# A change to a kernel

A Trainium2 kernel in raw Bass. Each change is traced through the code before it is run; then its result is given, and at the end why.

## The inputs

From the reference program:

~~~python
D_MODEL = 2048
BATCH = 1
SEQ = 256
DEPTH = 2
GRID_W = 64
CTX_LEN = 256
HD = 64
H_A = 8
D_A = H_A * HD
H_B = 12
HKV_B = 4
D_B = H_B * HD
KV_B = HKV_B * HD
H_C = 6
NOPE_C = 128
ROPE_DIM = 64
QK_C = NOPE_C + ROPE_DIM
V_C = 128
D_C = H_C * V_C
Q_LORA = 768
KV_LORA = 512
D_MIX = D_A + D_B + D_C
N_IN = 3 * D_A + D_B + 2 * KV_B + Q_LORA + KV_LORA + ROPE_DIM + D_MIX
NA_ROWS = 8
NA_COLS = 16
SW_WINDOW = 128
SW_BLOCK = 128
Q_BLOCK = 128
ROPE_BASE = 10000.0
ADA_SCALE = 0.5
EPS = 1e-6
NEG_INF = -1e30
DEPTH_2 = 1
N_META = 16
POOL_WIDTH = D_MODEL
POOL_WINDOWS = (2, 4, 8, 16)
N_POOL_GROUPS = len(POOL_WINDOWS)
POOL_GROUP = POOL_WIDTH // N_POOL_GROUPS
CONV_WIDTH = D_MODEL
CONV_K = 3
N_BRANCHES = 2
FFN_HIDDEN = ((8 * D_MODEL // 3 + 255) // 256) * 256
IN_PROJ_WIDTH = POOL_WIDTH + 3 * CONV_WIDTH + N_BRANCHES * D_MODEL
_drawn_inputs = setup_inputs
def setup_inputs(seed=0):
    out = dict(first_inputs(seed))
    for name, value in second_inputs(seed + 1).items():
        if name != "x":
            out[name + "_2"] = value
    return out
def setup_inputs(seed=0):
    import zlib
    import numpy as np
    out = dict(_drawn_inputs(seed))
    spreads = {}
    factors = {'norm_w': 8.0,
     'b_ada': 8.0,
     'qn_a': 8.0,
     'kn_a': 8.0,
     'rpb_a': 8.0,
     'qn_b': 8.0,
     'kn_b': 8.0,
     'sink_b': 8.0,
     'qa_norm': 8.0,
     'kva_norm': 8.0,
     'w_qb': 3.327,
     'qn_c': 8.0,
     'kn_c': 8.0,
     'norm_mix_g_2': 2.993,
     'b_gate_2': 8.0,
     'pool_scale_2': 47.021,
     'norm_ffn_g_2': 20.173,
     'norm_final_g_2': 7.772}
    for name, (base, spread) in spreads.items():
        noise = np.random.default_rng([zlib.crc32(name.encode()), seed]).standard_normal(out[name].shape)
        drawn = base * np.exp(spread * noise) if base else spread * noise
        out[name] = __import__('jax').numpy.asarray(drawn.astype(out[name].dtype))
    for name, factor in factors.items():
        out[name] = (out[name] * factor).astype(out[name].dtype)
    return out
~~~

## The kernel

This version passes the check below. Parts that the changes do not touch are left out, as marked.

~~~python
import concourse.bass as bass
import numpy as np
from concourse import mybir
F32 = mybir.dt.float32
F32R = mybir.dt.float32r
ALU = mybir.AluOpType
ACT = mybir.ActivationFunctionType
AXX = mybir.AxisListType.X
P = 128
D = 2048
DT = D // P
L = 256
DEPTH = 2
HD = 64
H_A, H_B, H_C = 8, 12, 6
# ... lines 16 to 18 left out
GRID_W, NA_COLS, NA_ROWS = 64, 16, 8
SW = 128
META = 16
N2 = META + L
FFN = 5632
FT = FFN // P
# ... lines 25 to 28 left out
CH = 1024
RAW = 4
RING = 3
# ... lines 32 to 43 left out
    at, out = 0, {}
# ... lines 45 to 56 left out
class Sig:
# ... lines 58 to 60 left out
    def up(self, *keys):
        self.n += self.step
        for k in keys:
            self.table[k if isinstance(k, tuple) else (k,)] = self.n
        return self.sem, self.step
    def at(self, *key):
        return self.sem, self.table[key] if Sig.known else 0
    def last(self):
        return self.sem, self.n
class Quiet:
    def then_inc(self, sem, step):
        return self
    def wait_ge(self, sem, n):
        return self
    def emit(self, *args, **kwargs):
        return self
    matmul = transpose = activation = tensor_tensor = tensor_scalar = scalar_tensor_tensor = emit
    tensor_copy = tensor_reduce = tensor_tensor_reduce = reciprocal = memset = dma_start = emit
class Group:
    def __init__(self, kind, layer, index, kt, width, cols, n, x, pieces, source, ready=None):
        self.kind, self.layer, self.index, self.kt, self.width, self.cols = kind, layer, index, kt, width, cols
        self.n, self.x, self.pieces, self.source, self.ready = n, x, pieces, source, ready
# ... lines 83 to 88 stand in the diff
def layer_groups(l):
    qa, ka, va = 0, 512, 1024
    qb, kb, vb = 1536, 2304, 2560
    cq, ckv, kpe, z = 2816, 3584, 4096, 4160
    nq = L if l else 2 * L
    tq, tk = nq // P, 4
# ... lines 95 to 100 left out
    for kind, cols, tt in (("ckv", cols_of(ckv, 512), tk), ("cq0", cols_of(cq, 512), tq),
                           ("cq1", cols_of(cq + 512, 256) + hb[8:], tq),
                           ("kvb", cols_of(kb, 256) + cols_of(vb, 256), tk), ("qb", hb[:8], tq),
                           ("ka", cols_of(ka, 512), tk), ("qa", cols_of(qa, 512), tq),
                           ("va", cols_of(va, 512), tk)):
# ... lines 106 to 116 left out
def tail_groups():
    def span(a):
        return [(a, a + 512)]
    mix, ffn = [], []
# ... lines 121 to 144 left out
        self.kind, self.tile = UNITS[unit]
# ... lines 146 to 161 left out
        self.queue, self.at, self.left = [], 0, {}
# ... lines 163 to 185 left out
        for g, after in zip(groups, groups[1:] + [None]):
# ... lines 187 to 221 left out
def make_plan():
# ... lines 223 to 225 left out
    mix, ffn = tail_groups()
# ... lines 227 to 290 left out
def build(nc, d):
# ... lines 292 to 298 left out
    a_ev, v_ev, p_ev, e_ev = sig("a_ev"), sig("v_ev"), sig("p_ev"), sig("e_ev")
# ... lines 300 to 314 left out
        at = place[0]
# ... lines 316 to 318 left out
    def sb(name, shape, dt, at):
        return nc.alloc_sbuf_tensor_at("sb_" + name, list(shape), dt, offset=at)
# ... lines 321 to 335 left out
    whi = own("whi", [P, RING, CH], F32R)
    whi_f = sb("whi_f", [P, RING, CH], F32, place[0] - 4 * RING * CH)
    wlo = own("wlo", [P, RING, CH], F32R)
    TB = 2048
    block = region(16 * TB * 2 + 32 * TB + 1024 + 12 * TB)
    HB = 16 * TB
    HH = sb("hi", [P, DT, 512], F32R, block)
    HL = sb("lo", [P, DT, 512], F32R, block + HB)
    HF = sb("hi_f", [P, DT, 512], F32, block)
    LF = sb("lo_f", [P, DT, 512], F32, block + HB)
    bias = [sb(f"bias{t}", [P, 9, 256], F32, block + HB + 3 * TB + t * 9 * 1024) for t in range(2)]
    t_at = block + 2 * HB
    T = sb("T", [P, 32, 512], F32, t_at)
    TR = sb("T_r", [P, 32, 512], F32R, t_at)
    VB = sb("vb", [P, 4, 256], F32, t_at + T_VB * TB)
    VA = sb("va", [P, 4, 512], F32, t_at + T_VA * TB)
    VC = sb("vc", [P, 4, 768], F32, block + 6 * TB)
    KP = sb("kp", [P, 4, HD], F32, t_at + 32 * TB)
    s_at = t_at + 32 * TB + 1024
    SC = sb("scr", [P, 12, 512], F32, s_at)
    SR = sb("scr_r", [P, 12, 512], F32R, s_at)
    PB = sb("p", [P, 2, 2, 512], F32, s_at)
    PT0 = sb("pt", [P, 2, 4, 256], F32, s_at + 4 * TB)
    PTC = sb("ptc", [P, 2, 2, 256], F32, s_at + 8 * TB)
    ZB = sb("zb", [P, 2, 512], F32, s_at + 10 * TB)
    NB = DT * N2 * 4
    PH = sb("pooled_hi", [P, DT, N2], F32R, block)
    PL = sb("pooled_lo", [P, DT, N2], F32R, block + NB)
    CHI = sb("conv_hi", [P, DT, N2], F32R, block + 2 * NB)
    CLO = sb("conv_lo", [P, DT, N2], F32R, block + 3 * NB)
    YA = sb("ya", [P, DT, N2], F32, block + 4 * NB)
    G4 = sb("g4", [P, 4, N2], F32, block + 5 * NB)
    FH = sb("ffn_hi", [P, FT, N2], F32R, block)
    FL = sb("ffn_lo", [P, FT, N2], F32R, block + FT * N2 * 4)
    hn_at = block + 2 * FT * N2 * 4
    NH = sb("hn_hi", [P, DT, N2], F32R, hn_at)
    NL = sb("hn_lo", [P, DT, N2], F32R, hn_at + NB)
    t3_at = hn_at + 2 * NB
    res_at = block + 153600 - NB
    assert t3_at + 4 * N2 * 4 <= res_at and block + 5 * NB + 4 * (N2 + 2) * 4 <= hn_at
    RES = sb("res", [P, DT, N2], F32, res_at)
    T2 = sb("tmp2", [P, 8, N2 + 16], F32, block + 3 * NB)
    T3 = sb("tmp3", [P, 4, N2], F32, t3_at)
    T4 = sb("tmp4", [P, 4, N2], F32, hn_at)
    SCALED = sb("scaled", [P, DT, L], F32, hn_at + 4 * N2 * 4)
    CV = sb("cv", [P, 4, N2 + 2], F32, block + 5 * NB)
    PS = nc.alloc_psum_tensor("ps", [P, 8, 512], F32)
# ... lines 383 to 385 left out
    def Pm(name, i, n=1):
        a = PARAM[name][0] + i
        return param[:, a:a + n]
# ... lines 389 to 413 left out
    def parts(g, k):
# ... lines 415 to 419 left out
            return ckv_parts(k)
        if g.x in ("hn", "latent"):
            a = 0 if g.kind == "ffn" else N2 - g.n
            return NH[:, k, a:a + g.n], NL[:, k, a:a + g.n]
        if g.x == "pooled":
# ... lines 425 to 430 stand in the diff
        return whi_f[:, idle_split[t.layer] % RING, 512 * h:512 * h + t.nk]
    idle_split = [next(g.m0 + LEAD for g in pl.groups if g.kind == "wout" and g.layer == l) for l in range(DEPTH)]
    def pt_of(t, h):
        if t.stream:
            return PTC[:, h, :, :]
        if t.layer and t.unit % 2:
            return T[:, T_QA:T_QA + 4, 256:512] if h else T[:, T_QB:T_QB + 4, 256:512]
        return PT0[:, h, :, :]
    def arow_of(g):
        return SC[:, 11, :] if g < ADA_FIRST else HF[:, 15, :]
    ada_opens = {8: 0, 20: 1}
    def ada_bank(g):
# ... lines 443 to 449 stand in the diff
                "kvb": (T_KB, Pm("kn_b", l))}
    heads_at = {"qa": (0, 8), "ka": (0, 8), "qb": (0, 8), "cq1": (256, 4), "kvb": (0, 4)}
    rope_kind = {"qb": 0, "cq1": 0, "kvb": 1}
    def squares_of(tag):
        if tag == "x":
# ... lines 455 to 457 left out
        if tag == 1:
            return T[:, 0, :], [T[:, 2, :], T[:, 3, :]], N2, 3, DT - 4
        if tag == "wo":
            return T2[:, 0, 0:N2], [T2[:, 2, 0:N2], T2[:, 3, 0:N2]], L, 3, DT - 4
# ... lines 462 to 468 left out
    def sync_engine(SP):
        SP.dma_start(param[:, :], d["param"]).then_inc(*param_in.up("in"))
        for n, what in enumerate(pl.loads):
            s = n % RAW
            if n >= RAW:
# ... lines 474 to 476 left out
                else:
                    SP.wait_ge(*lo.at(was[0].id, was[1]))
# ... lines 479 to 488 left out
    def tensor_engine(PE):
        def ada_chunk(g, c, n):
# ... lines 491 to 497 left out
            for j in range(2):
                k = 2 * c + j
                t = 32 * (k % 4)
                mm = PE.matmul(PS[t:t + 32, ada_bank(g), :], cond[:, k, :], raw[:, n % RAW, 512 * j:512 * j + 512],
                               start=k < 4, stop=k >= 12, tile_position=(0, t))
            mm.then_inc(*ada_used.up((g, c)))
        def ada_turn(g):
            PE.wait_ge(*a_ev.at("arow", g))
            for m in range(4):
                mm = PE.matmul(PS[:, ada_bank(g), 2 * m:2 * m + 2], arow_of(g)[:, m * P:(m + 1) * P], C("sum4"),
                               start=True, stop=True)
            mm.then_inc(*e_ev.up(("ada", g)))
        def mean(tag, buf, first, last, *keys):
            n, bank = squares_of(tag)[2:4]
            for t, a, w in token_tiles(n):
                mm = PE.matmul(PS[0:w, bank, t:t + 1], buf[:, a:a + w], C("mean"), start=first and t == 0, stop=last,
                               skip_group_check=True)
            mm.then_inc(*e_ev.up(*keys))
        def rstd_rows(tag):
            n, bank = squares_of(tag)[2:4]
            PE.wait_ge(*v_ev.at("recip", tag))
            for t, a, w in token_tiles(n):
                mm = PE.matmul(PS[:, bank, a:a + w], ssq[0:w, 0, t:t + 1].to_broadcast([w, P]), ident[0:w, 0:w],
                               start=True, stop=True)
            mm.then_inc(*e_ev.up(("rows", tag)))
        def ready(g, k):
# ... lines 524 to 533 left out
            elif g.ready == "pooled":
                PE.wait_ge(*v_ev.at("pooled", 4 * g.index + k))
            elif g.ready in ("conv", "mixed"):
                PE.wait_ge(*v_ev.at(g.ready, k))
            elif g.ready == "ffn":
                PE.wait_ge(*v_ev.at("ffn", k))
        def banks_left(g):
            for e in drains[g.kind]:
                PE.wait_ge(*{"a": a_ev, "v": v_ev, "p": p_ev}[e].at("free", g.id))
# ... lines 543 to 545 left out
        def chunk(g, c):
            m = g.m0 + c
            s = m % RING
            PE.wait_ge(*lo.at(g.id, c))
            if c == 0 and g.starts:
                banks_free(g)
            if c == 0 and g.kind == "wout" and g.index < 2:
                attention_left(g.layer, g.index)
            ks = range(c * g.kpc, min(g.kt, (c + 1) * g.kpc))
            for j, k in enumerate(ks):
                ready(g, k)
                if k == g.kt - 1 and g.after is not None:
# ... lines 558 to 564 stand in the diff
                        xt = slice(P * t, P * t + P)
                        PE.matmul(o, xh[:, xt], wh, start=k == 0, stop=False)
                        PE.matmul(o, xh[:, xt], wl, start=False, stop=False)
                        mm = PE.matmul(o, xl[:, xt], wh, start=False, stop=k == g.kt - 1)
                else:
                    for t in range(g.width // P):
                        o = PS[:, g.base + t, 0:g.n]
                        w = slice(w0 + t * P, w0 + t * P + P)
                        if g.kind == "kpe":
                            PE.matmul(o, whi[:, s, w], xh, start=k == 0, stop=False)
                            mm = PE.matmul(o, whi[:, s, w], xl, start=False, stop=k == g.kt - 1)
                            continue
                        PE.matmul(o, whi[:, s, w], xh, start=k == 0, stop=False)
                        PE.matmul(o, whi[:, s, w], xl, start=False, stop=False)
                        mm = PE.matmul(o, wlo[:, s, w], xh, start=False, stop=k == g.kt - 1)
            mm.then_inc(*used.up((g.id, c), *([("done", g.id)] if c == g.nch - 1 else [])))
        def evac(g, p):
            l = g.layer
            if g.kind == "kpe":
                if p == 0:
                    PE.wait_ge(*a_ev.at("kpt", l))
                    for t in range(4):
                        mm = PE.matmul(PS[:, g.base, t * P:t * P + HD], SC[:, 7, t * P:(t + 1) * P], C("fold"), start=True,
                                       stop=True)
                    mm.then_inc(*e_ev.up(("kpt", l)))
            elif g.kind in X_KINDS and g.kind != "va":
# ... lines 591 to 601 left out
                if g.kind in ("wqb", "wkvb"):
# ... lines 603 to 605 left out
                    mm = PE.transpose(PS[:, b, 2 * P:3 * P], r[:, 0:P], ident)
                else:
                    for i in range(2 if g.kind == "kvb" else 4):
                        mm = PE.transpose(PS[:, b, i * P:i * P + P], q[:, i * P:i * P + P], ident)
                mm.then_inc(*e_ev.up(("pb", *key)))
            elif g.kind in ("wout", "wo", "down"):
# ... lines 612 to 614 left out
                if k == npool:
                    PE.wait_ge(*p_ev.at("sq", tag, npool - 1))
                    PE.wait_ge(*v_ev.at("free", before_last(g).id))
# ... lines 618 to 623 left out
        def attention_left(l, half):
            slots = slots_of(l)
            last = len(slots) - 1
            if half == 0:
                PE.wait_ge(*maxed.at(l, last, 1))
            else:
                PE.wait_ge(*v_copied.at(l, last))
                PE.wait_ge(*a_copied.at(l, last))
                PE.wait_ge(*y_made.at(l, slots[last].unit, slots[last].stream))
                PE.wait_ge(*v_ev.at("ada", 19 if l == 0 else 23))
        def score(l, slots, s):
# ... lines 635 to 643 left out
            half = [slice(64 * h, 64 * h + 64) for h in range(2)]
# ... lines 645 to 658 left out
        def values(l, slots, s):
# ... lines 660 to 666 left out
            if t.kind == "C":
                for h in range(2):
                    a = P * (2 * t.tile + h)
                    for i, kt in enumerate(kts):
                        mm = PE.matmul(PS[:, O_BANK, 256 * h:256 * h + 256], VC[:, kt, a:a + P], pt_of(t, h)[:, i, :],
                                       start=i == 0, stop=i == len(kts) - 1)
            else:
                v, a = (VA, P * t.tile) if t.kind == "A" else (VB, P * (t.tile // 3))
                for i, kt in enumerate(kts):
                    for h in range(2):
                        o = PS[64 * h:64 * h + 64, O_BANK, 256 * t.stream:256 * t.stream + 256]
                        mm = PE.matmul(o, v[:, kt, a + 64 * h:a + 64 * h + 64], pt_of(t, h)[:, i, :], start=i == 0,
                                       stop=i == len(kts) - 1)
            mm.then_inc(*valued.up((l, t.unit, t.stream)))
        def att(l, slots, s):
            if s >= 4 and slots[s - 4].ends_stream:
                values(l, slots, s - 4)
            if 2 <= s < len(slots) + 2:
                t = slots[s - 2]
                for h in range(2):
# ... lines 687 to 689 left out
                    for kt in range(t.nk // P):
                        mm = PE.transpose(PS[:, 4 + h, kt * P:kt * P + P], p_of(t, h)[:, kt * P:kt * P + P], ident)
                    mm.then_inc(*turned.up((l, s - 2, h)))
# ... lines 693 to 724 left out
    O_BANK = 6
# ... lines 726 to 741 left out
    def scalar_engine(AC):
        def split(m):
# ... lines 744 to 750 left out
            if m >= RING:
                was = pl.splits[m - RING]
                AC.wait_ge(*used.at(was[0].id, was[1]))
            AC.activation(whi[:, s, 0:width], raw[:, r, 0:width], ACT.Copy).then_inc(*hi.up((g.id, c)))
        def ada_row(g):
# ... lines 756 to 758 left out
            AC.activation(arow_of(g), PS[:, ada_bank(g), :], ACT.Copy).then_inc(*a_ev.up(("arow", g)))
# ... lines 760 to 771 left out
        def root(tag):
# ... lines 773 to 776 left out
            if rest:
                ins = AC.activation(ssq[0:rest, 0, full:full + 1], PS[0:rest, bank, full:full + 1], ACT.Sqrt,
                                    bias=C("eps", rest))
            ins.then_inc(*a_ev.up(("root", tag)))
        def make_h(l, k):
# ... lines 782 to 785 left out
            for t in range(2):
                c = slice(256 * t, 256 * t + 256)
                ins = AC.activation(SC[:, 3 + i, c], SC[:, 1 + i, c], ACT.Identity, bias=ada[:, 48 * l + k, t:t + 1])
            ins.then_inc(*a_ev.up(("hb", l, k)))
            AC.wait_ge(*a_ev.last())
            if k == 0 and l:
                AC.wait_ge(*used.at("done", layer_last[l - 1].id))
            AC.activation(HH[:, k, :], SC[:, 3 + i, :], ACT.Copy).then_inc(*a_ev.up(("h", l, k)))
        def make_hn(tag, k):
# ... lines 795 to 800 stand in the diff
                AC.wait_ge(*used.at("done", gid))
            if g.kind == "z":
                i = 4 * g.index + p
                if g.index:
                    AC.wait_ge(*z_out[p].at(l, g.index - 1))
                AC.activation(SC[:, 8 + p, 0:g.n], PS[:, g.base + p, 0:g.n], ACT.Silu).then_inc(
                    *a_ev.up(("z", l, i), *([("free", gid)] if p == 3 else [])))
            elif g.kind == "kpe":
                kpe(g, p)
            elif g.kind == "va":
                if p < 4:
                    AC.activation(VA[:, p, :], PS[:, g.base + p, :], ACT.Copy).then_inc(
                        *a_ev.up(("va", l, p), *([("free", gid)] if p == 3 else [])))
            elif g.kind in X_KINDS:
# ... lines 815 to 822 left out
            elif g.kind == "u":
# ... lines 824 to 826 left out
                if k >= 2:
                    AC.wait_ge(*v_ev.at("pooled", k - 2))
                AC.activation(T2[:, 4 * (p % 2), 16 + N2 - g.n:16 + N2], PS[:, g.base + p, 0:g.n], ACT.Copy).then_inc(
                    *a_ev.up(("u", k), *([("free", gid)] if p == 3 else [])))
                AC.wait_ge(*v_ev.at("pool_sum", k))
                AC.activation(PH[:, k, 0:L], T2[:, 4 * (p % 2) + 3, 0:L], ACT.Copy).then_inc(*a_ev.up(("pooled", k)))
            elif g.kind == "gc":
                if g.index:
                    AC.wait_ge(*v_ev.at("conv_read", g.index - 1))
                for m in range(4):
                    ins = AC.activation(CV[:, m, META - 2:N2], PS[:, g.base + m, 0:g.n], ACT.Copy)
# ... lines 838 to 861 stand in the diff
                f = 2 * g.index + p
# ... lines 863 to 871 stand in the diff
            l = g.layer
            if p == 0:
                AC.activation(SC[:, 7, :], PS[:, g.base, :], ACT.Copy).then_inc(*a_ev.up(("kpt", l)))
                AC.wait_ge(*e_ev.at("kpt", l))
            t = p
            AC.activation(SC[:, 5, t * HD:(t + 1) * HD], PS[:, g.base, t * P:t * P + HD], ACT.Copy).then_inc(
                *a_ev.up(("kp", l, t)))
            AC.activation(SC[:, 5, 256 + t * HD:256 + (t + 1) * HD], PS[:, g.base, t * P:t * P + HD], ACT.Square,
                          accum_out=sk[:, t:t + 1]).then_inc(
                *a_ev.up(("sk", l, t), *([("free", g.id)] if t == 3 else [])))
        squared = {}
        def heads(g, p):
            l, nt = g.layer, g.n // P
            if p < nt:
# ... lines 886 to 899 left out
                elif g.kind == "kvb":
                    AC.activation(sq[:, 0:256], src[:, 0:256], ACT.Square).then_inc(*a_ev.up(("sqh", *key)))
                    AC.activation(VB[:, t, :], src[:, 256:512], ACT.Copy).then_inc(*a_ev.up(("read", *key)))
# ... lines 903 to 905 left out
                elif g.kind == "wkvb":
# ... lines 907 to 910 left out
                    AC.activation(VC[:, t, 2 * P * g.index:2 * P * g.index + 2 * P].rearrange("p (h c) -> p h c", c=P),
                                  v[:, :, P:256], ACT.Copy, scale=rq[:, t, 2:3]).then_inc(*a_ev.up(("read", *key)))
                else:
                    AC.activation(sq, src, ACT.Square).then_inc(*a_ev.up(("sqh", *key), ("read", *key)))
                if g.kind not in ("ckv", "cq0"):
# ... lines 916 to 919 left out
                    AC.activation(ssq[:, j, 0:n], ssq[:, j, 0:n], ACT.Sqrt, bias=C("eps"), scale=1.0 / d_).then_inc(
                        *a_ev.up(("root", *key)))
            t = p - 2
            if t >= 0:
# ... lines 924 to 927 left out
                free = [("free", g.id)] if t == nt - 1 else []
# ... lines 929 to 957 left out
                ins.then_inc(*a_ev.up(("pa", *key), *free))
        def latent_roots(l):
            AC.wait_ge(*v_ev.at("rq_sum", l))
            AC.activation(rq[:, :, 0], rq[:, :, 0], ACT.Sqrt, bias=C("eps"), scale=1.0 / Q_LORA)
            AC.activation(rq[:, :, 2], rq[:, :, 2], ACT.Sqrt, bias=C("eps"), scale=1.0 / KV_LORA).then_inc(
                *a_ev.up(("rq_root", l)))
        def make_cq(l, k):
# ... lines 965 to 967 left out
            if k == 2:
                AC.wait_ge(*used.at("done", first_last[l].id))
            AC.activation(cq_parts(k)[0][:, 0:n], T[:, T_CQ + k, 0:n], ACT.Copy, scale=Pm("qa_norm", 6 * l + k)).then_inc(
                *a_ev.up(("cq", l, k)))
        def make_kv(l, k):
            AC.activation(ckv_parts(k)[0], T[:, T_CKV + k, :], ACT.Copy, scale=Pm("kva_norm", 4 * l + k)).then_inc(
                *a_ev.up(("ckv", l, k)))
        def make_y(l, j):
# ... lines 976 to 981 left out
            AC.activation(HH[:, j, 0:n], y_rows(y)[:, 0:n], ACT.Copy).then_inc(*a_ev.up(("y_hi", l, j)))
# ... lines 983 to 993 left out
        def att(l, slots, s):
            if 2 <= s < len(slots) + 2:
# ... lines 996 to 1000 left out
                AC.activation(pt_of(t, 1)[:, :, P * t.qt:P * t.qt + P],
                              PS[:, 5, 0:t.nk].rearrange("p (a b) -> p a b", b=P), ACT.Copy).then_inc(
                    *a_copied.up((l, s - 2)))
        for st in pl.steps:
            if st[0] == "start":
# ... lines 1006 to 1008 left out
                AC.activation(cond[:, :, 0:2], param[:, a0:a0 + 2 * DT].rearrange("p (a b) -> p a b", b=2),
                              ACT.Silu).then_inc(*a_ev.up(("cond",)))
# ... lines 1011 to 1061 left out
    def vector_engine(VE):
        def mine(ins, *keys):
            return ins.then_inc(*v_ev.up(*keys))
        def split(m):
# ... lines 1066 to 1068 left out
            VE.wait_ge(*hi.at(g.id, c))
            if g.kind == "kpe":
                v = whi[:, s, 0:width].rearrange("p (a b) -> p a b", b=P)[:, :, HD:P]
                w_ = raw[:, r, 0:width].rearrange("p (a b) -> p a b", b=P)[:, :, HD:P]
                VE.tensor_tensor(v, w_, v.bitcast(F32), ALU.subtract).then_inc(*lo.up((g.id, c)))
                return
            VE.tensor_tensor(wlo[:, s, 0:width], raw[:, r, 0:width], whi[:, s, 0:width].bitcast(F32),
                             ALU.subtract).then_inc(*lo.up((g.id, c)))
# ... lines 1077 to 1085 left out
        def rstd(tag, dst):
# ... lines 1087 to 1094 left out
            VE.tensor_copy(dst[:, 0:n], PS[:, bank, 0:n]).then_inc(*v_ev.up(("rstd", tag)))
            VE.wait_ge(*v_ev.last())
# ... lines 1097 to 1103 left out
        def scaled(l, k):
            if k >= 2:
                VE.wait_ge(*a_ev.at("hb", l, k - 2))
            for t in range(2):
                c = slice(256 * t, 256 * t + 256)
# ... lines 1109 to 1111 left out
        def make_h(l, k):
            if k == 0:
                scaled(l, 0)
            if k + 1 < DT:
                scaled(l, k + 1)
            VE.wait_ge(*a_ev.at("h", l, k))
            VE.tensor_tensor(HL[:, k, :], SC[:, 3 + k % 2, :], HH[:, k, :].bitcast(F32), ALU.subtract).then_inc(
# ... lines 1119 to 1124 stand in the diff
                VE.wait_ge(*v_ev.at(tag, k - 2))
            VE.scalar_tensor_tensor(T2[:, 4 + k % 2, 0:n], RES[:, k, N2 - n:], Pm(wname, k), T2[:, 1, 0:n], ALU.mult,
                                    ALU.mult).then_inc(*v_ev.up(("xs", tag, k)))
        def make_hn(tag, k):
            n = N2 if tag == "hn_mix" else L
            if k == 0:
# ... lines 1131 to 1134 left out
            VE.tensor_tensor(NL[:, k, 0:n], T2[:, 4 + k % 2, 0:n], NH[:, k, 0:n].bitcast(F32),
                             ALU.subtract).then_inc(*v_ev.up((tag, k)))
        def evac(g, p):
            l, gid = g.layer, g.id
            if p == 0:
                VE.wait_ge(*used.at("done", gid))
            if g.kind in X_KINDS and g.kind != "va":
                heads(g, p)
            elif g.kind == "wout":
                k = 4 * g.index + p
                if k in (0, 6, 12):
                    VE.wait_ge(*xo_in[k].at(l))
                for t in range(1 if l else 2):
                    c = slice(256 * t, 256 * t + 256)
                    o = RES[:, k, META:] if l else T[:, k, c]
                    ins = VE.scalar_tensor_tensor(o, PS[:, g.base + p, c], ada[:, 48 * l + 2 * DT + k, t:t + 1],
                                                  T[:, 16 + k, c], ALU.mult, ALU.add)
# ... lines 1152 to 1158 stand in the diff
                    scaled_out(k)
            elif g.kind == "u":
                k, w_ = 4 * g.index + p, WINDOWS[g.index]
                base = 4 * (p % 2)
                if k == 0:
                    VE.wait_ge(*v_ev.at("hn_mix", DT - 1))
# ... lines 1165 to 1168 left out
                src, step = base, 1
                while step < w_:
                    dst = base + 1 + (src - base) % 2
                    a, b = 16 + N2 - g.n + 2 * step - 1, 16 + N2
                    VE.tensor_tensor(T2[:, dst, a:b], T2[:, src, a:b], T2[:, src, a - step:b - step], ALU.add).then_inc(
                        *v_ev.up())
                    VE.wait_ge(*v_ev.last())
                    src, step = dst, step * 2
                VE.scalar_tensor_tensor(T2[:, base + 3, 0:L], T2[:, src, 16 + META:16 + N2], 1.0 / w_,
                                        T2[:, base, 16 + META:16 + N2], ALU.mult, ALU.subtract).then_inc(
                    *v_ev.up(("pool_sum", k)))
                VE.wait_ge(*a_ev.at("pooled", k))
                VE.tensor_tensor(PL[:, k, 0:L], T2[:, base + 3, 0:L], PH[:, k, 0:L].bitcast(F32), ALU.subtract).then_inc(
                    *v_ev.up(("pooled", k)))
# ... lines 1183 to 1189 stand in the diff
                for m in range(4):
                    o = CV[:, m, META - 2:N2]
                    ins = VE.tensor_tensor(o, o, PS[:, g.base + m, 0:g.n], ALU.mult)
                ins.then_inc(*v_ev.up(("cv", g.index), ("free", gid)))
            elif g.kind == "gb":
                k = 4 * g.index + p
                Y = T3[:, p % 2, 0:L]
                VE.wait_ge(*v_ev.at("cv", g.index))
                if k >= 2:
                    VE.wait_ge(*v_ev.at("conv", k - 2))
                VE.tensor_scalar(Y, CV[:, p, META - 2:N2 - 2], Pm("conv_w", k), None, ALU.mult).then_inc(*v_ev.up())
                for tap in (1, 2):
# ... lines 1202 to 1218 stand in the diff
                if p == 0:
# ... lines 1220 to 1226 stand in the diff
                VE.wait_ge(*a_ev.at("mixed", k))
                VE.tensor_tensor(PL[:, k, 0:L], Y, PH[:, k, 0:L].bitcast(F32), ALU.subtract).then_inc(
                    *v_ev.up(("mixed", k)))
# ... lines 1230 to 1240 stand in the diff
            l, nt = g.layer, g.n // P
            if p < nt:
                t = p
                key = (g.id, t)
                sq, q, r = SC[:, t % 2, :], SC[:, 2 + t % 3, :], SC[:, 5 + t % 2, :]
                src = PS[:, g.base + t, :]
                j = 1 + (g.id * 4 + t) % 6
                lat = t < 2
                if t >= 3:
                    VE.wait_ge(*e_ev.at("pb", g.id, t - 3))
                if t >= 2 and g.kind == "wqb":
                    VE.wait_ge(*e_ev.at("pb", g.id, t - 2))
# ... lines 1253 to 1255 left out
                elif g.kind in heads_at:
# ... lines 1257 to 1264 left out
                    VE.wait_ge(*v_ev.last())
# ... lines 1266 to 1269 left out
                    if g.kind in rope_kind and lat:
# ... lines 1271 to 1273 left out
                        VE.wait_ge(*v_ev.last())
                        VE.tensor_tensor(q3, q3, r[:, 0:n * HD].rearrange("p (h c) -> p h c", c=HD), ALU.add).then_inc(
                            *v_ev.up(("made", *key)))
                else:
                    VE.wait_ge(*a_ev.at("sqh", *key))
                    if g.kind == "wqb":
# ... lines 1280 to 1283 left out
                        VE.wait_ge(*v_ev.last())
# ... lines 1285 to 1288 left out
                        VE.wait_ge(*v_ev.last())
                        VE.tensor_scalar(ssq[:, j, 2:4], ssq[:, j, 0:2], rq[:, t, 0:1], None, ALU.mult).then_inc(
                            *v_ev.up())
                        VE.wait_ge(*v_ev.last())
# ... lines 1293 to 1295 left out
                        if lat:
# ... lines 1297 to 1302 left out
                            VE.wait_ge(*v_ev.last())
# ... lines 1304 to 1310 left out
                    else:
                        VE.tensor_reduce(ssq[:, j, 0:2], sq[:, 0:256].rearrange("p (h c) -> p h c", c=P), AXX,
                                         ALU.add).then_inc(*v_ev.up())
                        VE.wait_ge(*v_ev.last())
# ... lines 1315 to 1318 left out
                        VE.wait_ge(*v_ev.last())
                        VE.tensor_scalar(ssq[:, j, 2:4], ssq[:, j, 0:2], rq[:, t, 2:3], None, ALU.mult).then_inc(
                            *v_ev.up())
                        VE.wait_ge(*v_ev.last())
# ... lines 1323 to 1327 left out
            if t >= 0:
                key = (g.id, t)
                free = [("free", g.id)] if t == nt - 1 else []
                if g.kind in ("wqb", "wkvb"):
# ... lines 1332 to 1336 left out
                    ins.then_inc(*v_ev.up(("pv", *key), *free))
                elif free:
                    v_ev.table["free", g.id] = v_ev.n
        def latent_norms(l):
# ... lines 1341 to 1344 left out
            VE.wait_ge(*v_ev.last())
            VE.tensor_tensor(rq[:, :, 1], rq[:, :, 0], rq[:, :, 0], ALU.mult).then_inc(*v_ev.up())
            VE.tensor_tensor(rq[:, :, 3], rq[:, :, 2], rq[:, :, 2], ALU.mult).then_inc(*v_ev.up())
            VE.wait_ge(*v_ev.last())
# ... lines 1349 to 1366 left out
        def score(l, slots, s):
            t = slots[s]
            for h in range(2):
# ... lines 1370 to 1372 left out
                if t.kind == "A" and t.tile == 0 and t.stream == 0 and h == 0:
                    VE.wait_ge(*p_ev.at("bias", l, t.qt))
# ... lines 1375 to 1378 left out
        def att(l, slots, s):
            if 1 <= s <= len(slots):
# ... lines 1381 to 1383 left out
                if t.kind == "B":
                    VE.tensor_tensor(st_[:, 1, :], st_[:, 1, :], st_[:, 3, :], ALU.add).then_inc(*v_ev.up())
                    VE.wait_ge(*v_ev.last())
                VE.reciprocal(st_[:, 2, :], st_[:, 1, :]).then_inc(*v_ev.up())
                VE.wait_ge(*v_ev.last())
# ... lines 1389 to 1411 left out
        for st in pl.steps:
            if st[0] == "start":
# ... lines 1414 to 1420 left out
                VE.wait_ge(*v_ev.last())
# ... lines 1422 to 1454 left out
            elif st[0] == "final":
                VE.wait_ge(*v_ev.at("x", "down", DT - 1))
                for k in range(DT - 4, DT):
                    scaled_out(k)
                VE.wait_ge(*v_ev.last())
# ... lines 1460 to 1468 left out
    def pool_engine(PO):
        def square(tag, k):
            acc, bufs, n, _, npool = squares_of(tag)
            if 1 <= k < npool:
                PO.wait_ge(*a_ev.at("sq", tag, k))
                if k > 1:
                    PO.wait_ge(*p_ev.last())
# ... lines 1476 to 1478 left out
        def make_rope(l):
# ... lines 1480 to 1483 left out
            PO.wait_ge(*p_ev.last())
# ... lines 1485 to 1487 left out
            PO.wait_ge(*p_ev.last())
        def swap(dst, src, n, kind, t, *keys):
            w_ = rope[:, kind, 1, t * HD:(t + 1) * HD].rearrange("p (b c) -> p b c", c=32)
            PO.wait_ge(*p_ev.last())
# ... lines 1492 to 1496 left out
            ins.then_inc(*p_ev.up(*keys))
        def heads(g, p):
# ... lines 1499 to 1513 left out
            elif g.kind == "wkvb":
                j = 1 + (g.id * 4 + t) % 6
                PO.wait_ge(*v_ev.at("rs", *key))
                if t >= 2:
                    PO.wait_ge(*e_ev.at("pb", g.id, t - 2))
# ... lines 1519 to 1522 left out
        def kpe(g, t):
# ... lines 1524 to 1526 left out
            if t >= 2:
                PO.tensor_copy(KP[:, t, :], src).then_inc(*p_ev.up(("kp", l, t), *([("free", g.id)] if t == 3 else [])))
# ... lines 1529 to 1532 left out
            PO.wait_ge(*p_ev.last())
# ... lines 1534 to 1542 left out
        def load_bias(l, t):
            PO.dma_start(bias[t][:, 0:8, :].rearrange("p a b -> p (a b)"), d["bias"][l, t]).then_inc(*bias_in[t].up(l))
            PO.memset(bias[t][:, 8, :], 0.0).then_inc(*p_ev.up())
# ... lines 1546 to 1550 left out
        for st in pl.steps:
# ... lines 1552 to 1588 left out
            elif st[0] == "attended":
                l, slots = st[1:]
                last = slots[-1]
                PO.wait_ge(*valued.at(l, last.unit, last.stream))
# ... lines 1593 to 1599 left out
                else:
                    PO.wait_ge(*y_made.at(l, last.unit, last.stream))
                    PO.dma_start(RES[:, :, 0:META], d["meta"]).then_inc(*meta_in.up("in"))
# ... lines 1603 to 1653 left out
def pack(inputs):
# ... lines 1655 to 1660 left out
    for n, what in enumerate(loads):
# ... lines 1662 to 1674 left out
        dst = stream[n, :, :nk * width].reshape(P, nk, width)
        at = 0
# ... lines 1677 to 1709 left out
    bias = np.zeros((DEPTH, 2, 2, GRID_W, H_A, 4, GRID_W), np.float32)
    for t in range(2):
        for half in range(2):
# ... lines 1713 to 1716 left out
    bias = bias.reshape(DEPTH, 2, P, H_A * 256)
# ... lines 1718 to 1739 left out
~~~

## The check

Each version is built for the chip and then run in the instruction-level simulator with its race detector on. The run must end, and the outputs must be finite and agree with the reference within bounds. A version can fail by a data race, a semaphore race, a deadlock, NaN or inf, wrong values, a read of memory that it has not written, or a refusal by the build. The simulator fills memory that was never written with NaN and refuses most reads of bytes that still belong to an earlier tile.

## Change 1, to the kernel above

~~~diff
--- before.py
+++ after.py
@@ -83,6 +83,7 @@
         self.kpc = CH // width
         self.nch = -(-kt // self.kpc)
         self.base = self.before = self.after = self.id = None
+PAIRED = ("ya", "gb", "ga", "gbr", "mix", "wo", "ffn", "down")
 X_KINDS = ("ckv", "cq0", "cq1", "kvb", "qb", "ka", "qa", "va", "wqb", "wkvb")
 def cols_of(a, n, step=HD):
     return [(c, c + step) for c in range(a, a + n, step)]
@@ -425,6 +426,16 @@
             return PH[:, 4 * g.index + k, 0:g.n], PL[:, 4 * g.index + k, 0:g.n]
         a, b = {"conv": (CHI, CLO), "mixed": (PH, PL), "ffn": (FH, FL)}[g.x]
         return a[:, k, 0:g.n], b[:, k, 0:g.n]
+    NX = sb("hn_x", [P, 2, DT, N2], F32R, hn_at)
+    PX = sb("pooled_x", [P, 2, DT, N2], F32R, block)
+    CX = sb("conv_x", [P, 2, DT, N2], F32R, block + 2 * NB)
+    FX = sb("ffn_x", [P, 2, FT, N2], F32R, block)
+    def both_parts(g, k):
+        if g.x == "pooled":
+            k += 4 * g.index
+        v = {"hn": NX, "latent": NX, "pooled": PX, "mixed": PX, "conv": CX, "ffn": FX}[g.x]
+        a = META if g.x == "latent" else 0
+        return v[:, :, k, a:a + L]
     def p_of(t, h):
         if t.s % 3 < 2:
             return PB[:, t.s % 3, h, 0:t.nk]
@@ -443,7 +454,7 @@
         return 6 + g % 2 if g < ADA_FIRST else 7
     drains = {"z": "a", "kpe": "a", "ckv": "av", "cq0": "av", "cq1": "av", "kvb": "av", "qb": "av", "ka": "av",
               "qa": "av", "va": "a", "wqb": "av", "wkvb": "av", "wout": "v", "u": "a", "gc": "a", "ya": "v", "v": "v",
-              "gb": "v", "ga": "a", "gbr": "a", "mix": "v", "wo": "v", "ffn": "av", "down": "v"}
+              "gb": "v", "ga": "v", "gbr": "v", "mix": "v", "wo": "v", "ffn": "v", "down": "v"}
     def norm_tiles(l):
         return {"qa": (T_QA, wq[:, 4 * l:4 * l + 1]), "ka": (T_KA, Pm("kn_a", l)),
                 "qb": (T_QB, wq[:, 4 * l + 1:4 * l + 2]), "cq1": (T_QB + 4, wq[:, 4 * l + 1:4 * l + 2]),
@@ -558,7 +569,13 @@
                     banks_free(g.after)
                 w0 = j * g.width
                 xh, xl = parts(g, k)
-                if g.kind in X_KINDS:
+                if g.kind in PAIRED:
+                    both = both_parts(g, k)
+                    for t in range(4):
+                        w = slice(w0 + t * P, w0 + t * P + P)
+                        PE.matmul(PS[:, g.base + t, :], whi[:, s, w], both, start=k == 0, stop=False)
+                        mm = PE.matmul(PS[:, g.base + t, 0:L], wlo[:, s, w], xh, start=False, stop=k == g.kt - 1)
+                elif g.kind in X_KINDS:
                     wh, wl = whi[:, s, w0:w0 + g.width], wlo[:, s, w0:w0 + g.width]
                     for t in range(g.n // P):
                         o = PS[:, g.base + t, 0:g.width]
@@ -795,6 +812,8 @@
             n = N2 if tag == "hn_mix" else L
             AC.wait_ge(*v_ev.at("xs", tag, k))
             AC.activation(NH[:, k, 0:n], T2[:, 4 + k % 2, 0:n], ACT.Copy).then_inc(*a_ev.up((tag, k)))
+        def half(dst, g, p):
+            AC.activation(dst, PS[:, g.base + p, L:], ACT.Copy).then_inc(*a_ev.up(("half", g.id, p)))
         def evac(g, p):
             l, gid = g.layer, g.id
             if p == 0:
@@ -838,24 +857,32 @@
                 ins.then_inc(*a_ev.up(("gc", g.index), ("free", gid)))
             elif g.kind == "gb":
                 k = 4 * g.index + p
+                if k >= 2:
+                    AC.wait_ge(*v_ev.at("conv_y", k - 2))
+                half(T3[:, 2 + p % 2, 0:L], g, p)
                 AC.wait_ge(*v_ev.at("conv_y", k))
                 AC.activation(CHI[:, k, 0:L], T3[:, p % 2, 0:L], ACT.Copy).then_inc(*a_ev.up(("conv", k)))
             elif g.kind == "ga":
                 k = 4 * g.index + p
-                if k >= 2:
-                    AC.wait_ge(*v_ev.at("gated", k - 2))
-                AC.activation(T3[:, 2 + p % 2, 0:L], PS[:, g.base + p, 0:L], ACT.Sigmoid,
-                              bias=Pm("b_gate", k)).then_inc(
-                    *a_ev.up(("ga", k), *([("free", gid)] if p == 3 else [])))
+                AC.wait_ge(*(v_ev.at("gated", k - 2) if k >= 2 else v_ev.at("conv_y", DT - 2 + k)))
+                half(T3[:, 2 + p % 2, 0:L], g, p)
+                AC.wait_ge(*v_ev.at("ga_sum", k))
+                AC.activation(T3[:, 2 + p % 2, 0:L], T3[:, 2 + p % 2, 0:L], ACT.Sigmoid, bias=Pm("b_gate", k)).then_inc(
+                    *a_ev.up(("ga", k)))
             elif g.kind == "gbr":
                 if g.index:
                     AC.wait_ge(*v_ev.at("mix_read", g.index - 1))
                 for m in range(4):
-                    ins = AC.activation(G4[:, m, 0:L], PS[:, g.base + m, 0:L], ACT.Sigmoid,
+                    half(G4[:, m, 0:L], g, m)
+                AC.wait_ge(*v_ev.at("gbr_sum", g.index))
+                for m in range(4):
+                    ins = AC.activation(G4[:, m, 0:L], G4[:, m, 0:L], ACT.Sigmoid,
                                         bias=Pm("b_gate", DT + 4 * g.index + m))
-                ins.then_inc(*a_ev.up(("gbr", g.index), ("free", gid)))
+                ins.then_inc(*a_ev.up(("gbr", g.index)))
             elif g.kind == "mix":
                 k = 4 * g.index + p
+                AC.wait_ge(*(v_ev.at("mixed", k - 2) if k >= 2 else v_ev.at("conv", DT - 2 + k)))
+                half(T3[:, p % 2, 0:L], g, p)
                 AC.wait_ge(*v_ev.at("mix_y", k))
                 AC.activation(PH[:, k, 0:L], T3[:, p % 2, 0:L], ACT.Copy).then_inc(*a_ev.up(("mixed", k)))
             elif g.kind == "ffn":
@@ -863,9 +890,11 @@
                 if f == 0:
                     AC.wait_ge(*v_ev.at("hn_ffn", DT - 1))
                 if f >= 2:
-                    AC.wait_ge(*v_ev.at("ffn_y", f - 2))
-                AC.activation(T3[:, 2 + p, 0:L], PS[:, g.base + p, 0:L], ACT.Silu).then_inc(
-                    *a_ev.up(("silu", f), *([("free", gid)] if p == 1 else [])))
+                    AC.wait_ge(*v_ev.at("ffn", f - 2))
+                half(T3[:, 2 + p, 0:L], g, p)
+                half(T3[:, p, 0:L], g, 2 + p)
+                AC.wait_ge(*v_ev.at("gate", f))
+                AC.activation(T3[:, 2 + p, 0:L], T3[:, 2 + p, 0:L], ACT.Silu).then_inc(*a_ev.up(("silu", f)))
                 AC.wait_ge(*v_ev.at("ffn_y", f))
                 AC.activation(FH[:, f, 0:L], T3[:, p, 0:L], ACT.Copy).then_inc(*a_ev.up(("ffn", f)))
         def kpe(g, p):
@@ -1119,6 +1148,9 @@
                 *v_ev.up(("h", l, k)))
         def scaled_out(k):
             VE.tensor_scalar(SCALED[:, k, :], RES[:, k, META:], Pm("norm_final", k), None, ALU.mult).then_inc(*v_ev.up())
+        def both_sums(dst, g, p, *keys):
+            VE.wait_ge(*a_ev.at("half", g.id, p))
+            VE.tensor_tensor(dst, dst, PS[:, g.base + p, 0:L], ALU.add).then_inc(*v_ev.up(*keys))
         def scaled_hn(tag, k):
             n, wname = (N2, "norm_mix") if tag == "hn_mix" else (L, "norm_ffn")
             if k >= 2:
@@ -1152,7 +1184,9 @@
                 ins.then_inc(*v_ev.up(("x", l, k), *([("free", gid)] if p == 3 else [])))
             elif g.kind in ("wo", "down"):
                 k = 4 * g.index + p
-                VE.tensor_tensor(RES[:, k, META:], RES[:, k, META:], PS[:, g.base + p, 0:L], ALU.add).then_inc(
+                VE.tensor_tensor(RES[:, k, META:], RES[:, k, META:], PS[:, g.base + p, 0:L], ALU.add).then_inc(*v_ev.up())
+                VE.wait_ge(*v_ev.last())
+                VE.tensor_tensor(RES[:, k, META:], RES[:, k, META:], PS[:, g.base + p, L:], ALU.add).then_inc(
                     *v_ev.up(("x", g.kind, k), *([("free", gid)] if p == 3 else [])))
                 if g.kind == "down" and k < DT - 4:
                     VE.wait_ge(*v_ev.last())
@@ -1183,7 +1217,13 @@
             elif g.kind == "ya":
                 for m in range(4):
                     k = 4 * g.index + m
-                    ins = VE.tensor_scalar(YA[:, k, 0:L], PS[:, g.base + m, 0:L], Pm("pool_scale", k), None, ALU.mult)
+                    VE.tensor_scalar(YA[:, k, 0:L], PS[:, g.base + m, 0:L], Pm("pool_scale", k), None, ALU.mult).then_inc(
+                        *v_ev.up())
+                VE.wait_ge(*v_ev.last())
+                for m in range(4):
+                    k = 4 * g.index + m
+                    ins = VE.scalar_tensor_tensor(YA[:, k, 0:L], PS[:, g.base + m, L:], Pm("pool_scale", k), YA[:, k, 0:L],
+                                                  ALU.mult, ALU.add)
                 ins.then_inc(*v_ev.up(("ya", g.index), ("free", gid)))
             elif g.kind == "v":
                 VE.wait_ge(*a_ev.at("gc", g.index))
@@ -1202,17 +1242,26 @@
                     VE.wait_ge(*v_ev.last())
                     VE.scalar_tensor_tensor(Y, CV[:, p, META - 2 + tap:N2 - 2 + tap], Pm("conv_w", DT * tap + k), Y,
                                             ALU.mult, ALU.add).then_inc(*v_ev.up())
+                both_sums(T3[:, 2 + p % 2, 0:L], g, p)
                 VE.wait_ge(*v_ev.last())
-                VE.tensor_tensor(Y, Y, PS[:, g.base + p, 0:L], ALU.mult).then_inc(
+                VE.tensor_tensor(Y, Y, T3[:, 2 + p % 2, 0:L], ALU.mult).then_inc(
                     *v_ev.up(("conv_y", k), *([("free", gid), ("conv_read", g.index)] if p == 3 else [])))
                 VE.wait_ge(*a_ev.at("conv", k))
                 VE.tensor_tensor(CLO[:, k, 0:L], Y, CHI[:, k, 0:L].bitcast(F32), ALU.subtract).then_inc(
                     *v_ev.up(("conv", k)))
             elif g.kind == "ga":
                 k = 4 * g.index + p
+                if k >= 2:
+                    VE.wait_ge(*v_ev.at("gated", k - 2))
+                both_sums(T3[:, 2 + p % 2, 0:L], g, p, ("ga_sum", k), *([("free", gid)] if p == 3 else []))
                 VE.wait_ge(*a_ev.at("ga", k))
                 VE.tensor_tensor(YA[:, k, 0:L], YA[:, k, 0:L], T3[:, 2 + p % 2, 0:L], ALU.mult).then_inc(
                     *v_ev.up(("gated", k)))
+            elif g.kind == "gbr":
+                if g.index:
+                    VE.wait_ge(*v_ev.at("mix_read", g.index - 1))
+                for m in range(4):
+                    both_sums(G4[:, m, 0:L], g, m, *([("gbr_sum", g.index), ("free", gid)] if m == 3 else []))
             elif g.kind == "mix":
                 k = 4 * g.index + p
                 Y = T3[:, p % 2, 0:L]
@@ -1220,7 +1269,9 @@
                     VE.wait_ge(*a_ev.at("gbr", g.index))
                 if k >= 2:
                     VE.wait_ge(*v_ev.at("mixed", k - 2))
-                VE.tensor_tensor(Y, PS[:, g.base + p, 0:L], G4[:, p, 0:L], ALU.mult).then_inc(
+                both_sums(Y, g, p)
+                VE.wait_ge(*v_ev.last())
+                VE.tensor_tensor(Y, Y, G4[:, p, 0:L], ALU.mult).then_inc(
                     *v_ev.up(*([("free", gid), ("mix_read", g.index)] if p == 3 else [])))
                 VE.wait_ge(*v_ev.last())
                 VE.tensor_tensor(Y, Y, YA[:, k, 0:L], ALU.add).then_inc(*v_ev.up(("mix_y", k)))
@@ -1230,11 +1281,13 @@
             elif g.kind == "ffn":
                 f = 2 * g.index + p
                 Y = T3[:, p, 0:L]
-                VE.wait_ge(*a_ev.at("silu", f))
                 if f >= 2:
                     VE.wait_ge(*v_ev.at("ffn", f - 2))
-                VE.tensor_tensor(Y, T3[:, 2 + p, 0:L], PS[:, g.base + 2 + p, 0:L], ALU.mult).then_inc(
-                    *v_ev.up(("ffn_y", f), *([("free", gid)] if p == 1 else [])))
+                both_sums(T3[:, 2 + p, 0:L], g, p, ("gate", f))
+                both_sums(Y, g, 2 + p, *([("free", gid)] if p == 1 else []))
+                VE.wait_ge(*a_ev.at("silu", f))
+                VE.wait_ge(*v_ev.last())
+                VE.tensor_tensor(Y, T3[:, 2 + p, 0:L], Y, ALU.mult).then_inc(*v_ev.up(("ffn_y", f)))
                 VE.wait_ge(*a_ev.at("ffn", f))
                 VE.tensor_tensor(FL[:, f, 0:L], Y, FH[:, f, 0:L].bitcast(F32), ALU.subtract).then_inc(*v_ev.up(("ffn", f)))
         def heads(g, p):
~~~

### Trace

1. The diff, in order.
- `PAIRED` names eight kinds.
- `NX`, `PX`, `CX`, `FX` and `both_parts` add views over the hi/lo pairs.
- `drains` changes `ga`, `gbr` and `ffn` to "v".
- `chunk` gains a 512-column matmul with `whi` and a 256-column one with `wlo`.
- ACT gains `half`, used in gb, ga, gbr, mix and ffn on T3 and G4, with changed waits.
- VectorE gains `both_sums`, a gbr branch and second adds for ya, wo and down.

2. Do the new views name the old bytes? NB = 16*272*4 = 17408. NH is at hn_at and NL at hn_at+NB, and `NX` steps its second dim by DT*N2*4 = NB. PH/PL sit at block and block+NB, and CHI/CLO at block+2NB and block+3NB; `PX` and `CX` agree. FH/FL are 44*272*4 = 47872 apart, which is the step of `FX`. Partitions come from dim 0 only. `ready(g, k)` waits on VectorE events such as ("pooled", k), raised by the low-part subtract, which follows the high-part copy. Both halves are written before the read.

3. Does the column start agree? `parts` gives a = 0 for ffn and N2 - g.n otherwise, so 16 at g.n = 256. `both_parts` gives 16 only for x == "latent". The x of gb, ga and gbr is set in left-out lines of `tail_groups`. Every evacuation of these kinds takes 0:L, and a separate name "latent" fits n = L. Nothing printed contradicts it.

4. Product and PSUM. For t = 0..3, `PS[:, g.base + t, :]` is 512 fp32, which is 2 KiB or one bank. The k = 0 matmul with start writes all 512 columns and sets their bits: 0:256 gets whi*xh and 256:512 gets whi*xl. The wlo matmul without start adds wlo*xh to 0:256. Later k add to both. The sum of halves is the old three-term product. Only the left half receives stop=True. The Trainium skill states that the last flag has no observable effect and that the first flag clears the bits of a whole bank × the quadrants written; whether the simulator's group check wants the right half closed is not printed. The output is [P,512] and the moving operand [P,2,256]: equal counts, 512 columns, within the moving limit. The width is 512 for four pieces, consistent with p up to 3 and with ffn banks base..base+3.

5. Release of banks. ga: ACT reads `L:` in `half`, VectorE waits ("half", id, p), reads 0:L, and raises "free" at p == 3. All four halves precede that. gbr raises "free" at m == 3 likewise. In ffn at p = 1 the second sum waits for half 3, and earlier ACT halves come before it in that event count, so "v" alone covers both readers. gb and mix raise "free" after `both_sums`. ya and wo/down put it on the second PSUM read. Does anything still ask for a_ev "free" of ga? `drains` chooses the engine, and it was changed accordingly.

6. Bank collision between ACT and VectorE: could both read one bank at once? In gb, the taps before `both_sums` read CV only. In ffn, while VectorE sums bank base+p, ACT reads base+2+p. In gbr, VectorE sums bank m after half m, while ACT is on m+1. Each same-bank pair is ordered by the half event.

7. T3 slots 2 and 3 in gb, which are new users. k = 0: ACT writes T3[:,2] with no slot wait. T3 starts at block+130560 and slot 2 at 132736; SC starts at 132096, so slot 2 lies on SC[:,0] of the attention phase. Are old readers finished? ACT has by then waited for VectorE's ("xs", ...) and "pool_sum", and for PE's "done" of gb, which lie long after layer 1's attention. k = 2: it waits ("conv_y", 0), whose instruction reads slot 2. k = 15 waits 13. Closed.

8. ga after gb: k = 0 waits conv_y 14 (slot 2) and k = 1 waits 15 (slot 3); both slots were last read there. k = 2 waits gated 0. The in-place sigmoid waits ga_sum k, and VectorE waits ("ga", k) before multiplying. VectorE's added wait on its own gated k-2 is already behind it.

9. mix: ACT for k = 0 waits ("conv", 14), the last VectorE read of T3[:,0]; k = 1 waits 15. k = 2 waits mixed 0, raised after PL is made from slot 0. VectorE then waits for the half, adds, waits on `last`, multiplies by G4, waits, and adds YA. No cycle: ACT's half at k needs only k-2, and VectorE's mix_y needs that half. These waits require gb to come before ga and mix in the steps; CV and G4 share block+5NB, which already demands gb before gbr.

10. gbr: G4 overlays CV. At index 0 ACT writes G4 after its own wait on conv_y 15, which follows all taps. At index 1 it waits mix_read 0, on the p = 3 multiply by G4. Sigmoids wait gbr_sum. Does VectorE reach this branch? Its ga branch existed while `drains` said "a" for ga, so dispatch is not by that table; the dispatch itself is left out. The branch runs its m loop once, as the ACT branch did.

11. ffn: f = 0 waits hn_ffn 15, past all mix uses of T3. f = 1 uses slots 3 and 1, free by the same point. f = 2 waits ("ffn", 0), which follows the reads of slots 0 and 2. VectorE posts gate f, ACT does the silu, and VectorE waits silu and `last` before the product. ACT's copy into FH waits ffn_y. Both engines run p = 0 then p = 1 without a cycle.

12. ya, wo, down: ya multiplies both halves by pool_scale, with a wait between. RES is added to twice with a wait between; ("x", kind, k) is on the second, so ACT's squares and `scaled_out` see the full sum. Each instruction has one PSUM input. Each added matmul read is F32R SBUF and each added VectorE operand is fp32.

13. The riskiest new access is ACT writing T3 slots 2 and 3 in gb and then ga; `v_ev.at("conv_y", k - 2)` and `DT - 2 + k` close it. What remains open is how the build or simulator takes the right half without `stop=True` and the 3-D moving operand. No printed line leads to a failure, so the forecast is that the version passes.

Verdict before the run: it passes the check (chance of passing: 79 in 100).

### Result

The version read memory that it had not written, or went out of bounds.

~~~text
RuntimeError: Attempt to read data for sbuf tensor sb_pooled_x_100 (id: 57) accessed memory that's potentially conflicting with
  - sb_pooled_hi_83 (line 321, 
~~~

## Trying a fix

The message names `sb_pooled_x_100` (id 57) as the tensor read and `sb_pooled_hi_83`, allocated at line 321, as a conflicting owner; the rest of the list is cut. ACT writes `PH[:, k, 0:L]` and VectorE writes `PL[:, k, 0:L]` through their own tensors. The change's `both_parts` then makes PE read the same bytes through a second allocation, `PX`. The addresses agree, since NB is 17408, but the bytes still belong to `pooled_hi`. The repair has to give writers and the paired read one allocation. `CX`, `NX` and `FX` carry the same slip. Making the paired tensors the only allocations, with the hi and lo names as slices of them, cures every printed and left-out writer at the definitions, without editing each write.

~~~diff
--- before.py
+++ after.py
@@ -361,15 +361,15 @@
     ZB = sb("zb", [P, 2, 512], F32, s_at + 10 * TB)
     NB = DT * N2 * 4
-    PH = sb("pooled_hi", [P, DT, N2], F32R, block)
-    PL = sb("pooled_lo", [P, DT, N2], F32R, block + NB)
-    CHI = sb("conv_hi", [P, DT, N2], F32R, block + 2 * NB)
-    CLO = sb("conv_lo", [P, DT, N2], F32R, block + 3 * NB)
+    PX = sb("pooled_x", [P, 2, DT, N2], F32R, block)
+    PH, PL = PX[:, 0, :, :], PX[:, 1, :, :]
+    CX = sb("conv_x", [P, 2, DT, N2], F32R, block + 2 * NB)
+    CHI, CLO = CX[:, 0, :, :], CX[:, 1, :, :]
     YA = sb("ya", [P, DT, N2], F32, block + 4 * NB)
     G4 = sb("g4", [P, 4, N2], F32, block + 5 * NB)
-    FH = sb("ffn_hi", [P, FT, N2], F32R, block)
-    FL = sb("ffn_lo", [P, FT, N2], F32R, block + FT * N2 * 4)
+    FX = sb("ffn_x", [P, 2, FT, N2], F32R, block)
+    FH, FL = FX[:, 0, :, :], FX[:, 1, :, :]
     hn_at = block + 2 * FT * N2 * 4
-    NH = sb("hn_hi", [P, DT, N2], F32R, hn_at)
-    NL = sb("hn_lo", [P, DT, N2], F32R, hn_at + NB)
+    NX = sb("hn_x", [P, 2, DT, N2], F32R, hn_at)
+    NH, NL = NX[:, 0, :, :], NX[:, 1, :, :]
     t3_at = hn_at + 2 * NB
     res_at = block + 153600 - NB
@@ -427,8 +427,4 @@
         a, b = {"conv": (CHI, CLO), "mixed": (PH, PL), "ffn": (FH, FL)}[g.x]
         return a[:, k, 0:g.n], b[:, k, 0:g.n]
-    NX = sb("hn_x", [P, 2, DT, N2], F32R, hn_at)
-    PX = sb("pooled_x", [P, 2, DT, N2], F32R, block)
-    CX = sb("conv_x", [P, 2, DT, N2], F32R, block + 2 * NB)
-    FX = sb("ffn_x", [P, 2, FT, N2], F32R, block)
     def both_parts(g, k):
         if g.x == "pooled":
~~~

Each paired read now uses the allocation through which both halves were written, at unchanged addresses and with no added space. Slices of slices already occur in `pt_of(t, h)[:, i, :]`. The remaining risks are an ownership test wider than the bytes named, a left-out use that needs a tensor handle, and the right PSUM half never receiving stop, which the first fault may have hidden. None is shown by a printed line, so passing is likelier than not. Chance of passing: 77 in 100.

The patched version passed the check.

The run confirms that one allocation per pair is accepted, and that the right PSUM half without `stop=True` and the 3-D moving operand pass this check. The patched version was not run on a chip. Addresses, instructions and waits stay the same, so the patch only quiets the check; it gives up no overlap and no part of the change. Only the pooled pair was named by the message; the `CX`, `FX` and `NX` hunks were not tested alone.

## Why change 1 failed

The deciding rule is that bytes belong to the tensor that wrote them, and most reads through another allocation, a matmul's operand here, are refused even where the addresses agree. It comes from the message and from the check's description. `sb` calls `nc.alloc_sbuf_tensor_at`, so each call makes a separate tensor. Before the change these lines were safe because `parts` returned slices of the very tensors that ACT and VectorE had written.

The Trainium skill's SBUF page says an operand is a start address with steps and counts, so a chip would read the same bytes, and the waits are the same. Only the checker objects; neither version was run on a chip.

The trace in hindsight. Step 2 went wrong. It ended "Both halves are written before the read", which is true of the bytes, but it assumed without checking that a write through `PH` counts for a read through `PX`.

The printed code showed the gap: in the failing version no printed instruction has `PX`, `CX`, `FX` or `NX` as an output. Where VectorE reads the high part back as fp32 for the subtract, the kernel keeps the tensor with `PH[:, k, 0:L].bitcast(F32)`.

Step 13's "No printed line leads to a failure" falls with it, and it named the T3 slots as the riskiest access instead of the new views. The two questions it left open, the right half without `stop=True` and the 3-D moving operand, are both in the patched version too, so neither is refused by the build or simulator. The arithmetic in steps 2 and 7 recounts correctly.

To carry over. When a change adds a second allocation over live bytes to get a wider view, check that the bytes it reads were last written through that same allocation. Matching addresses satisfy the machine but not this simulator; slices or a bitcast of one tensor do both.
